# Opening of the PE program: bank for the conditioning-vector transpose, and warm-up matmuls moved onto the two banks of the modulation projection

A Trainium2 kernel in raw Bass, reviewed for correctness before it was run.

## The reference

~~~python
import jax, jax.numpy as jnp
from jax import lax
import numpy as np
D_MODEL = 1024
BATCH = 1
SEQ = 512
DEPTH = 1
DEC_BATCH = 1
DEC_SEQ = 1024
PAST_LEN = 128
D_MIX = D_MODEL
A_WIDTH = D_MIX // 2
B_WIDTH = D_MIX - A_WIDTH
CHUNK = 128
A_HEADS = 4
A_HEAD_DIM = A_WIDTH // A_HEADS
POOL_WINDOWS = (2, 4, 8, 16)
B_GROUPS = len(POOL_WINDOWS)
B_GROUP_DIM = B_WIDTH // B_GROUPS
N_GROUPS = 4
EXPERTS_PER_GROUP = 8
N_EXPERTS = N_GROUPS * EXPERTS_PER_GROUP
TOP_K = 2
D_EXPERT = D_MODEL // 2
ROW_BLOCK = 128
N_MOD = 6
LN_EPS = 1e-5
ALPHA = (2.0 * DEPTH) ** 0.25
BETA = (8.0 * DEPTH) ** -0.25
kernel_name = "hybrid_sgu_pool_hmoe_encoder"
def layer_norm(x, g, b):
    xf = x.astype(jnp.float32)
    mu = jnp.mean(xf, axis=-1, keepdims=True)
    xc = xf - mu
    var = jnp.mean(xc * xc, axis=-1, keepdims=True)
    return (xc * lax.rsqrt(var + LN_EPS) * g + b).astype(x.dtype)
def multiscale_pool(p):
    bsz, s, _ = p.shape
    pg = p.reshape(bsz, s, B_GROUPS, B_GROUP_DIM).astype(jnp.float32)
    cs = jnp.concatenate([jnp.zeros((bsz, 1, B_GROUPS, B_GROUP_DIM), jnp.float32),
                          jnp.cumsum(pg, axis=1)], axis=1)
    t = jnp.arange(s)
    outs = []
    for g, w in enumerate(POOL_WINDOWS):
        lo = jnp.clip(t - w // 2, 0, s)
        hi = jnp.clip(t + w // 2, 0, s)
        win_sum = cs[:, hi, g] - cs[:, lo, g]
        cnt = (hi - lo).astype(jnp.float32)[None, :, None]
        outs.append(win_sum / cnt - pg[:, :, g])
    return jnp.stack(outs, axis=2).astype(p.dtype)
def token_mixer(h, w_in, v_norm_g, v_norm_b, w_spatial, b_spatial, w_pool, pool_scale, w_out):
    bsz, s, _ = h.shape
    z = h @ w_in
    za = jax.nn.gelu(z[..., :2 * A_WIDTH])
    u = za[..., :A_WIDTH]
    v = layer_norm(za[..., A_WIDTH:], v_norm_g, v_norm_b)
    v = v.reshape(bsz, s // CHUNK, CHUNK, A_HEADS, A_HEAD_DIM)
    v = jnp.einsum('hqp,bnphc->bnqhc', w_spatial, v) + b_spatial.T[:, :, None]
    a_out = u * v.reshape(bsz, s, A_WIDTH)
    pooled = multiscale_pool(z[..., 2 * A_WIDTH:])
    b_out = jnp.einsum('bsgc,gcd->bsgd', pooled, w_pool).reshape(bsz, s, B_WIDTH) * pool_scale
    return jnp.concatenate([a_out, b_out], axis=-1) @ w_out
def grouped_experts(h, e_id, e_w, w_gate_up, w_down):
    t_tok, d = h.shape
    tk = t_tok * TOP_K
    flat_e = e_id.reshape(-1)
    flat_w = e_w.reshape(-1)
    order = jnp.argsort(flat_e)
    sorted_e = flat_e[order]
    sorted_tok = (order // TOP_K).astype(jnp.int32)
    sorted_w = flat_w[order].astype(h.dtype)
    counts = jnp.bincount(flat_e, length=N_EXPERTS)
    padded = (counts + ROW_BLOCK - 1) // ROW_BLOCK * ROW_BLOCK
    seg_start = jnp.cumsum(counts) - counts
    pad_end = jnp.cumsum(padded)
    pad_start = pad_end - padded
    dest = pad_start[sorted_e] + jnp.arange(tk) - seg_start[sorted_e]
    n_blocks = -(-(tk + N_EXPERTS * (ROW_BLOCK - 1)) // ROW_BLOCK)
    rows = n_blocks * ROW_BLOCK
    buf_tok = jnp.full((rows,), t_tok, jnp.int32).at[dest].set(sorted_tok)
    buf_w = jnp.zeros((rows,), h.dtype).at[dest].set(sorted_w)
    block_e = jnp.minimum(jnp.searchsorted(pad_end, jnp.arange(n_blocks) * ROW_BLOCK, side='right'),
                          N_EXPERTS - 1)
    h_pad = jnp.concatenate([h, jnp.zeros((1, d), h.dtype)], axis=0)
    def block_fn(args):
        tok, w, e = args
        xb = h_pad[tok]
        gu = xb @ w_gate_up[e]
        y = (jax.nn.silu(gu[:, :D_EXPERT]) * gu[:, D_EXPERT:]) @ w_down[e]
        return y * w[:, None]
    yb = lax.map(block_fn, (buf_tok.reshape(n_blocks, ROW_BLOCK),
                            buf_w.reshape(n_blocks, ROW_BLOCK), block_e))
    out = jnp.zeros((t_tok + 1, d), h.dtype).at[buf_tok].add(yb.reshape(rows, d))
    return out[:t_tok]
def hierarchical_moe(h, w_route_group, b_route_group, w_route_expert, b_route_expert, w_gate_up, w_down):
    t_tok = h.shape[0]
    g_logits = (h @ w_route_group).astype(jnp.float32) + b_route_group
    g_prob = jax.nn.softmax(g_logits, axis=-1)
    g_idx = jnp.argmax(g_logits, axis=-1)
    g_w = jnp.take_along_axis(g_prob, g_idx[:, None], axis=-1)[:, 0]
    e_logits = (h @ w_route_expert).astype(jnp.float32).reshape(t_tok, N_GROUPS, EXPERTS_PER_GROUP) + b_route_expert
    e_logits = jnp.take_along_axis(e_logits, g_idx[:, None, None], axis=1)[:, 0]
    top_v, top_j = lax.top_k(e_logits, TOP_K)
    e_w = jax.nn.softmax(top_v, axis=-1) * g_w[:, None]
    e_id = g_idx[:, None].astype(jnp.int32) * EXPERTS_PER_GROUP + top_j.astype(jnp.int32)
    return grouped_experts(h, e_id, e_w, w_gate_up, w_down)
def encoder_layer(x, c, w_ada, b_ada, w_in, v_norm_g, v_norm_b, w_spatial, b_spatial, w_pool, pool_scale,
                  w_out, ln1_g, ln1_b, w_route_group, b_route_group, w_route_expert, b_route_expert,
                  w_gate_up, w_down, ln2_g, ln2_b):
    bsz, s, d = x.shape
    mod = (jax.nn.silu(c) @ w_ada + b_ada).reshape(bsz, 1, N_MOD, d)
    sh1, sc1, g1, sh2, sc2, g2 = (mod[:, :, i] for i in range(N_MOD))
    h = x * (1 + sc1) + sh1
    mix = token_mixer(h, w_in, v_norm_g, v_norm_b, w_spatial, b_spatial, w_pool, pool_scale, w_out)
    x = layer_norm(ALPHA * x + g1 * mix, ln1_g, ln1_b)
    h = x * (1 + sc2) + sh2
    y = hierarchical_moe(h.reshape(bsz * s, d), w_route_group, b_route_group, w_route_expert,
                         b_route_expert, w_gate_up, w_down).reshape(bsz, s, d)
    return layer_norm(ALPHA * x + g2 * y, ln2_g, ln2_b)
def trunk(x, c, w_ada, b_ada, w_in, v_norm_g, v_norm_b, w_spatial, b_spatial, w_pool, pool_scale,
          w_out, ln1_g, ln1_b, w_route_group, b_route_group, w_route_expert, b_route_expert,
          w_gate_up, w_down, ln2_g, ln2_b):
    for l in range(DEPTH):
        x = encoder_layer(x, c, w_ada[l], b_ada[l], w_in[l], v_norm_g[l], v_norm_b[l], w_spatial[l],
                          b_spatial[l], w_pool[l], pool_scale[l], w_out[l], ln1_g[l], ln1_b[l],
                          w_route_group[l], b_route_group[l], w_route_expert[l], b_route_expert[l],
                          w_gate_up[l], w_down[l], ln2_g[l], ln2_b[l])
    return x
def setup_inputs(seed: int = 0) -> dict:
    key = jax.random.key(seed)
    ks = jax.random.split(key, 26)
    L = DEPTH
    def nrm(k, shape, s):
        return jax.random.normal(k, shape, jnp.float32) * s
    return {
        "x_prompt": nrm(ks[0], (BATCH, SEQ, D_MODEL), 1.0),
        "x_sample": nrm(ks[1], (DEC_BATCH, DEC_SEQ, D_MODEL), 1.0),
        "c_prompt": nrm(ks[2], (BATCH, D_MODEL), 1.0),
        "c_sample": nrm(ks[3], (DEC_BATCH, D_MODEL), 1.0),
        "w_ada": nrm(ks[4], (L, D_MODEL, N_MOD * D_MODEL), D_MODEL ** -0.5),
        "b_ada": nrm(ks[5], (L, N_MOD * D_MODEL), 0.02),
        "w_in": nrm(ks[6], (L, D_MODEL, 2 * A_WIDTH + B_WIDTH), D_MODEL ** -0.5),
        "v_norm_g": 1.0 + nrm(ks[7], (L, A_WIDTH), 0.02),
        "v_norm_b": nrm(ks[8], (L, A_WIDTH), 0.02),
        "w_spatial": nrm(ks[9], (L, A_HEADS, CHUNK, CHUNK), CHUNK ** -0.5),
        "b_spatial": 1.0 + nrm(ks[10], (L, A_HEADS, CHUNK), 0.1),
        "w_pool": nrm(ks[11], (L, B_GROUPS, B_GROUP_DIM, B_GROUP_DIM), B_GROUP_DIM ** -0.5),
        "pool_scale": 1.0 + nrm(ks[12], (L, B_WIDTH), 0.1),
        "w_out": nrm(ks[13], (L, D_MIX, D_MODEL), BETA * D_MIX ** -0.5),
        "ln1_g": 1.0 + nrm(ks[14], (L, D_MODEL), 0.02),
        "ln1_b": nrm(ks[15], (L, D_MODEL), 0.02),
        "w_route_group": nrm(ks[16], (L, D_MODEL, N_GROUPS), D_MODEL ** -0.5),
        "b_route_group": nrm(ks[17], (L, N_GROUPS), 0.01),
        "w_route_expert": nrm(ks[18], (L, D_MODEL, N_EXPERTS), D_MODEL ** -0.5),
        "b_route_expert": nrm(ks[19], (L, N_GROUPS, EXPERTS_PER_GROUP), 0.01),
        "w_gate_up": nrm(ks[20], (L, N_EXPERTS, D_MODEL, 2 * D_EXPERT), D_MODEL ** -0.5),
        "w_down": nrm(ks[21], (L, N_EXPERTS, D_EXPERT, D_MODEL), BETA * D_EXPERT ** -0.5),
        "ln2_g": 1.0 + nrm(ks[22], (L, D_MODEL), 0.02),
        "ln2_b": nrm(ks[23], (L, D_MODEL), 0.02),
    }
def reference(x_prompt, x_sample, c_prompt, c_sample, w_ada, b_ada, w_in, v_norm_g, v_norm_b, w_spatial,
              b_spatial, w_pool, pool_scale, w_out, ln1_g, ln1_b, w_route_group, b_route_group,
              w_route_expert, b_route_expert, w_gate_up, w_down, ln2_g, ln2_b):
    y_prompt = trunk(x_prompt, c_prompt, w_ada, b_ada, w_in, v_norm_g, v_norm_b, w_spatial, b_spatial,
                     w_pool, pool_scale, w_out, ln1_g, ln1_b, w_route_group, b_route_group,
                     w_route_expert, b_route_expert, w_gate_up, w_down, ln2_g, ln2_b)
    y_sample = trunk(x_sample, c_sample, w_ada, b_ada, w_in, v_norm_g, v_norm_b, w_spatial, b_spatial,
                     w_pool, pool_scale, w_out, ln1_g, ln1_b, w_route_group, b_route_group,
                     w_route_expert, b_route_expert, w_gate_up, w_down, ln2_g, ln2_b)
    return (y_prompt, y_sample)
_drawn_inputs = setup_inputs
def setup_inputs(seed=0):
    import zlib
    import numpy as np
    out = dict(_drawn_inputs(seed))
    spreads = {}
    factors = {'v_norm_g': 5.944,
     'v_norm_b': 8.0,
     'b_route_group': 20.694,
     'b_route_expert': 13.566,
     'ln2_g': 7.961,
     'ln2_b': 8.214,
     'b_spatial': 3.036,
     'pool_scale': 2.76}
    for name, (base, spread) in spreads.items():
        noise = np.random.default_rng([zlib.crc32(name.encode()), seed]).standard_normal(out[name].shape)
        drawn = base * np.exp(spread * noise) if base else spread * noise
        out[name] = __import__('jax').numpy.asarray(drawn.astype(out[name].dtype))
    for name, factor in factors.items():
        out[name] = (out[name] * factor).astype(out[name].dtype)
    return out
~~~

## The kernel before

This version read memory that it had not written, or went out of bounds:

~~~text
RuntimeError: Attempt to read data for psum tensor bank6 (id: 7) accessed memory that's partially uninitialized
~~~

Parts that the change does not touch are left out, as marked.

~~~python
from contextlib import ExitStack
import concourse.bass as bass
from concourse import mybir
F32 = mybir.dt.float32
F32R = mybir.dt.float32r
I32 = mybir.dt.int32
ACT = mybir.ActivationFunctionType
ALU = mybir.AluOpType
AX = mybir.AxisListType
P = 128
D = 1024
KD = D // P
SEQS = (512, 1024)
T = sum(SEQS)
NT = T // P
SEQ_TILES = ((0, SEQS[0] // P), (SEQS[0] // P, NT))
AW = D // 2
HEADS = 4
WINDOWS = (2, 4, 8, 16)
NG = 4
EPG = 8
NE = NG * EPG
DE = D // 2
KE = DE // P
NMOD = 6
EPS = 1e-5
ALPHA = 2.0 ** 0.25
PAIRS = 2 * T
MAXBLK = (PAIRS + NE * P) // P
TAB = MAXBLK + 2
EBLK = T // P
COLS = NE * EBLK
NO_ROW = 4096.0
FAR = 1e30
ROUND = float(3 * 2 ** 22 * P)
F_SLOTS = 4
F_BANKS = 4
GU_SLOTS = 7
DN_SLOTS = 4
ADA_N = 256
CB = 2 * KD
NCOL = CB + HEADS + len(WINDOWS)
PT = 2 * P
NP = T // PT
FIRST_PAIRS, LAST_PAIRS = (0, 2), (1, 5)
EDGE = 8
HALO = 16
PW = HALO + PT + EDGE
ADA0_SLOTS = 3
WIN_SLOTS = 3
N_OPEN = 2
POINTS = ((0, "k6"), (0, "k7"),
# ... lines 53 to 55 left out
POINT_BANK = {"k6": 6, "k7": 7, "u1": 2, "u3": 3, "p1": 4, "p3": 5}
POINT_ORDER = ("k6", "k7", "u1", "u3", "p1", "p3")
N_LATE = len(POINTS)
Z_AT = (1, 0, 2, 3, 4, 5)
PE_TILES = (NT - 4, NT - 3)
# ... lines 61 to 78 left out
def encoder(nc, ins, outs):
    ctx = ExitStack()
    with ctx:
        names = []
        def sem(name):
            names.append(name)
            return ctx.enter_context(nc.semaphore(name))
# ... lines 86 to 98 left out
        KB = 1024
# ... lines 100 to 144 left out
        KEPT0 = r.at
        ident = r.take("ident", [P, P])
        half_neg = r.take("half_neg", [P, 1])
        c_cols = r.take("c_cols", [P, KD, 2])
# ... lines 149 to 171 left out
        c_in = r.take("c_in", [2 * KD, P])
        c_act = r.take("c_act", [2 * KD, P])
        col_rows = r.take("col_rows", [NCOL, P])
        cols = r.take("cols", [P, NCOL])
# ... lines 176 to 316 left out
        ps = [ctx.enter_context(nc.psum_tensor(f"bank{b}", [P, 512], F32)) for b in range(8)]
        mod_d = nc.dram_tensor("mod_rows", (2, NMOD * D), F32).ap()
        h2_d = nc.dram_tensor("h2_rows", (1 + T, D), F32).ap()
        x1_d = nc.dram_tensor("x1_rows", (T, D), F32).ap()
        y_d = nc.dram_tensor("y_rows", (PAIRS, D), F32).ap()
# ... lines 322 to 332 left out
        S = {n: sem(n) for n in (
            "c_loaded rows_loaded small_loaded sp_rows_loaded wsp_loaded ident_made c_silu cT_made c_ready mod_init"
            " colsT_made cols_ready wspT_made wspT_ready rowsum_made rowsum_ready off_made off_ready"
            " edge_iota spl_ones"
# ... lines 337 to 573 left out
                    load_x1(2 * t + 1)
        @block.gpsimd
        def _(pool):
            st = Steps(pool, S["pool_steps"], S["pool_carrier"])
            st.done(pool.memset(ident[:], 0.0))
            st.sync()
            nc.gpsimd.affine_select(out=ident[:], in_=ident[:], compare_op=ALU.not_equal, fill=1.0, base=0,
                                    pattern=[[-1, P]], channel_multiplier=1).then_inc(S["ident_made"], 1)
            st.done(pool.memset(half_neg[:], -0.5))
            nc.gpsimd.iota(edge_i[:], pattern=[[1, EDGE]], base=0, channel_multiplier=0,
                           allow_small_or_imprecise_dtypes=True).then_inc(S["edge_iota"], 1)
            pool.wait_ge(S["ada_made"], KD + N_OPEN)
            pool.memset(sp_l[:], 1.0).then_inc(S["spl_ones"], 1)
            def power(t):
                pool.wait_ge(S["v_stats"], t + 1)
                nc.gpsimd.tensor_tensor(v_rstd[:], v_mv[:, 1:2], half_neg[:], ALU.pow).then_inc(S["v_rs"], 1)
            def add_rows(i, where):
                if (i, where) in POINTS:
                    n = POINTS.index((i, where))
                    c = 2 * D + n * ADA_N
                    pool.wait_ge(S["late_row"], n + 1)
                    if n >= 2:
                        pool.wait_ge(S[f"rows_added{n % 2}"], 64 * (n // 2))
                    rows, w = (open_rows if n < N_OPEN else late_rows)[n % 2], ADA_N // 4
                    for j in range(4):
                        nc.gpsimd.dma_start(mod_d[:, c + j * w:c + (j + 1) * w], rows[32 * j:32 * j + 2, :], accum_op=ALU.add).then_inc(S[f"rows_added{n % 2}"], 16)
            def routing_consts():
                pool.wait_ge(S["z2_l_made"], 2)
                pool.memset(ones[:], 1.0).then_inc(S["rt_consts"], 1)
                pool.memset(earlier[:, 0, :], 0.0).then_inc(S["rt_consts"], 1)
                st.done(pool.memset(tri[:], 1.0))
                st.sync()
                nc.gpsimd.affine_select(out=tri[:], in_=tri[:], compare_op=ALU.is_gt, fill=0.0, base=0,
                                        pattern=[[1, P]], channel_multiplier=-1).then_inc(S["rt_consts"], 1)
                for dst, pattern, at, step in ((iota_c[:], [[-1, P]], 0, 0), (iota_b[:], [[P, COLS]], 0, 0), (iota_p[:], [[0, 1]], 0, 1), (tiles128[:], [[P, EBLK]], 0, 0),
                                               (rev[:], [[-1, NE]], NE, 0), (first_row[:], [[T, NE]], 0, 0),
                                               (vals[:, 0, :], [[P, NT]], 1, 1), (vals[:, 1, :], [[-P, NT]], -1, -1)):
                    nc.gpsimd.iota(dst, pattern=pattern, base=at, channel_multiplier=step,
                                   allow_small_or_imprecise_dtypes=True).then_inc(S["rt_consts"], 1)
            pool.wait_ge(S["mod_init"], 32)
            add_rows(0, "k6")
            add_rows(0, "k7")
            power(0)
            power(1)
            for i in range(1, NP):
                for where in ("u1", "u3", "p1", "p3"):
                    add_rows(i, where)
                if i == NP - 1:
                    routing_consts()
                power(2 * i)
                power(2 * i + 1)
            def rstd_of(t):
                pool.wait_ge(S["var_ready"], t + 1)
                nc.gpsimd.tensor_tensor(rstd[:], mv[:, 1:2], half_neg[:], ALU.pow).then_inc(S["rstd_ready"], 1)
            for t in range(NT):
                rstd_of(t)
            pool.wait_ge(S["tab_ready"], 1)
            pool.wait_ge(S["h2_stored"], 16 * NT)
            pool.wait_ge(S["x1_ready"], NT)
            def column(i):
                return pool.value_load(block_c[0:1, bass.ds(i, 1)], min_val=0, max_val=COLS - 1)
            def gather(i, first=False):
                if not first:
                    pool.wait_ge(S["gathered"], 16 * i)
                    pool.wait_ge(S["xgT_made"], i)
                nc.gpsimd.tensor_copy(g_idx[:], table_g[:, bass.ds(0 if first else column(i), 1)]).then_inc(S["idx_ready"], 1)
                pool.wait_ge(S["idx_ready"], i + 1)
                pool.sem_inc(S["pool_carrier"], 1)
                nc.gpsimd.indirect_dma_start(out=xg[:], out_offset=None, in_=h2_d,
                                             in_offset=bass.IndirectOffsetOnAxis(ap=g_idx[:, 0:1], axis=0)).then_inc(S["gathered"], 16)
            def clear_last():
                pool.wait_ge(S["tab_ready"], 2)
                st.done(nc.gpsimd.tensor_copy(s_idx[:], table_s[:, bass.ds(column(last_block), 1)]))
                st.sync()
                nc.gpsimd.indirect_dma_start(out=y_d, out_offset=bass.IndirectOffsetOnAxis(ap=s_idx[:, 0:1], axis=0),
                                             in_=y_sb[:], in_offset=None, bounds_check=PAIRS - 1,
                                             oob_is_err=False).then_inc(S["y_scattered"], 16)
            def scatter(i):
                pool.wait_ge(S["y_scattered"], 16 * i + 16)
                nc.gpsimd.tensor_copy(s_idx[:], table_s[:, bass.ds(column(i), 1)]).then_inc(S["y_idx"], 1)
                pool.wait_ge(S["y_idx"], i + 1)
                pool.wait_ge(S["y_ready"], i + 2)
                pool.sem_inc(S["pool_carrier"], 1)
                nc.gpsimd.indirect_dma_start(out=y_d, out_offset=bass.IndirectOffsetOnAxis(ap=s_idx[:, 0:1], axis=0),
                                             in_=y_sb[:], in_offset=None, bounds_check=PAIRS - 1,
                                             oob_is_err=False).then_inc(S["y_scattered"], 16)
            gather(0, first=True)
            pool.wait_ge(S["g2_row"], 2)
            nc.gpsimd.dma_start(mod_d[:, 5 * D:], g2_rows[:], accum_op=ALU.add).then_inc(S["g2_added"], 16)
            st.done(pool.memset(y_sb[:], 0.0))
            pool.wait_ge(S["eid_ready"], 1)
            n_blocks = pool.value_load(block_n[0:1, 0:1], min_val=NE, max_val=MAXBLK)
            last_block = pool.value_load(block_n[0:1, 1:2], min_val=NE - 1, max_val=MAXBLK - 1)
            gather(1)
            gather(2)
            gather(3)
            clear_last()
            scatter(0)
            with pool.Fori(2, n_blocks) as i:
                gather(i + 2)
                scatter(i - 1)
            nc.gpsimd.iota(iota_t[:], pattern=[[1, T]], base=0, channel_multiplier=0,
                           allow_small_or_imprecise_dtypes=True).then_inc(S["rt_consts"], 1)
            pool.wait_ge(S["gathered"], 16 * (n_blocks + 2))
            pool.sem_inc(S["pool_carrier"], 1)
            for t in range(NT):
                pool.wait_ge(S["f_stats"], 2 * t + 2)
                st.done(nc.gpsimd.tensor_scalar(f_varr[:, t:t + 1], f_sqsum[:, t:t + 1], 1.0 / D, EPS, ALU.mult, ALU.add))
                st.sync()
                nc.gpsimd.tensor_tensor(f_rstd[:, t:t + 1], f_varr[:, t:t + 1], half_neg[:], ALU.pow).then_inc(S["f_rstd_made"], 1)
        @block.scalar
        def _(act):
            act.wait_ge(S["c_loaded"], 32)
            nc.scalar.activation(c_act[:], c_in[:], ACT.Silu).then_inc(S["c_silu"], 1)
            act.wait_ge(S["cT_made"], 1)
            c_ps = ps[6][:, 0:2 * KD].rearrange("p (s k) -> p k s", s=2)
            nc.scalar.activation(c_cols[:], c_ps, ACT.Copy).then_inc(S["c_ready"], 1)
            def copy_x0(b):
                first = 1 if b % 2 == 0 else 0
                nc.scalar.activation(h_raw[0][:, 4 * (b % 2) + first:4 * (b % 2) + 4, b // 2 * P:(b // 2 + 1) * P],
                                     ps[b][:, first * P:].rearrange("p (k m) -> p k m", k=4 - first), ACT.Copy).then_inc(S["x0_ready"], 1)
            def high_h(t):
                half = slice(t % 2 * P, (t % 2 + 1) * P)
                act.wait_ge(S["h_ready"], t - 1)
                nc.scalar.activation(hT_h[t // 2 % 2][:, :, half], h_raw[t // 2 % 2][:, :, half], ACT.Copy).then_inc(S["hT_h_made"], 1)
            def mod_row_out(k):
                act.wait_ge(S["ada_made"], k + 1)
                if k >= 2:
                    act.wait_ge(S["mod_cols"], k - 1)
                nc.scalar.activation(mod_rows[k % 2][0:98, :], ps[6 + k % 2][0:98, 0:ADA_N // 4], ACT.Copy).then_inc(S["mod_row"], 1)
            def high_win(k):
                act.wait_ge(win_loaded[k % WIN_SLOTS], 16 * (k // WIN_SLOTS + 1))
                for part in ((slice(0, AW), slice(AW, 3 * AW)) if k == 0 else (slice(0, 3 * AW),)):
                    nc.scalar.activation(win_h[:, k, part], win_raw[k % WIN_SLOTS][:, part], ACT.Copy).then_inc(S["win_h_made"], 1)
            def k_high(k):
                act.wait_ge(S["k_mod"], k + 1)
                nc.scalar.activation(hT_h[0][:, k, :], h_raw[0][:, k, :], ACT.Copy).then_inc(S["k_high"], 1)
            def open_row(n):
                act.wait_ge(S["ada_made"], KD + n + 1)
                nc.scalar.activation(open_rows[n][0:98, :], ps[6 + n][0:98, 0:ADA_N // 4], ACT.Copy).then_inc(S["late_row"], 1)
            mod_row_out(0)
            act.wait_ge(S["colsT_made"], 1)
            nc.scalar.activation(cols[:], ps[7][:, 0:NCOL], ACT.Copy).then_inc(S["cols_ready"], 1)
            high_win(0)
            act.wait_ge(S["xT_made"], 2)
            copy_x0(1)
            copy_x0(3)
            k_high(0)
            act.wait_ge(S["x0_used"], 3)
            copy_x0(0)
            copy_x0(2)
            high_win(1)
            mod_row_out(1)
            high_win(2)
            for k in range(1, KD):
                k_high(k)
                if k + 1 < KD:
                    mod_row_out(k + 1)
                else:
                    open_row(0)
                if k + 2 < KD:
                    high_win(k + 2)
            def row_out(i, where):
                if (i, where) in POINTS:
                    n = POINTS.index((i, where))
                    act.wait_ge(S["late_made"], n - N_OPEN + 1)
                    if n >= N_OPEN + 2:
                        act.wait_ge(S[f"rows_added{n % 2}"], 64 * (n // 2))
                    nc.scalar.activation(late_rows[n % 2][0:98, :], ps[POINT_BANK[where]][0:98, 0:ADA_N // 4], ACT.Copy).then_inc(S["late_row"], 1)
            def gelu_u(i, b):
                act.wait_ge(S["u_made"], 2 * i + b + 1)
                nc.scalar.activation(z2T[:, Z_AT[i], 2 * b:2 * b + 2, :], ps[b][:].rearrange("p (k m) -> p k m", k=2), ACT.Gelu_apprx_tanh).then_inc(S["u_gelu"], 1)
            def gelu_v(t):
                act.wait_ge(S["v_made"], t + 1)
                if t >= 2:
                    act.wait_ge(S["a_ready"], t // 2)
                nc.scalar.activation(v_sb[:, t % 2, :], ps[4 + t % 2][:], ACT.Gelu_apprx_tanh).then_inc(S["v_gelu"], 1)
            def copy_p(i, b):
                act.wait_ge(S["p_made"], 2 * i + b + 1)
                act.wait_ge(S["p_kept"], i)
                nc.scalar.activation(pbuf[:, 2 * b:2 * b + 2, HALO:HALO + PT], ps[2 + b][:].rearrange("p (k m) -> p k m", k=2), ACT.Copy).then_inc(S["p_copied"], 1)
            def high_z(t, s, pair):
                if not (isinstance(t, int) and t < 2):
                    act.wait_ge(S["mix_made"], t - 1)
                nc.scalar.activation(z2_h[s][:], z_cols(pair, s), ACT.Copy).then_inc(S["z2_h_made"], 1)
            def high_wout(b):
                for j in range(KD // 2):
                    act.wait_ge(wout_loaded[j], 16 * (b + 1))
                    nc.scalar.activation(wout_h[:, 2 * j:2 * j + 2, 2 * b, :], wout_raw[:, 2 * j:2 * j + 2, 2 * b, :], ACT.Copy).then_inc(S["wout_h_made"], 1)
            high_h(2)
            high_h(3)
            gelu_u(0, 0)
            gelu_u(0, 1)
            open_row(1)
            gelu_v(0)
            gelu_v(1)
            copy_p(0, 0)
            copy_p(0, 1)
            act.wait_ge(S["wspT_made"], 1)
            nc.scalar.activation(w_spT[:], ps[4][:].rearrange("p (h q) -> p h q", h=HEADS), ACT.Copy).then_inc(S["wspT_ready"], 1)
            act.wait_ge(S["rowsum_made"], 1)
            nc.scalar.activation(sp_r[0:1, :], ps[5][0:1, :], ACT.Copy, scale=-2.0).then_inc(S["rowsum_ready"], 1)
            for i in range(1, NP):
                if i == NP - 1:
                    for p in range(2):
                        act.wait_ge(S[f"rows_added{p}"], 64 * (N_LATE // 2))
                gelu_u(i, 0)
                row_out(i, "u1")
                if i == 1:
                    act.wait_ge(S["off_made"], 1)
                    nc.scalar.activation(s_off[:], ps[4][:].rearrange("p (h q) -> p h q", h=HEADS), ACT.Copy).then_inc(S["off_ready"], 1)
                gelu_u(i, 1)
                row_out(i, "u3")
                if i == NP - 1:
                    act.wait_ge(S["v_made"], NT - 2)
                    act.wait_ge(S["b_copied"], 2)
                    act.wait_ge(S["fb_copied"], 1)
                    high_z(0, 0, 0)
                    high_z(1, 1, 0)
                copy_p(i, 0)
                row_out(i, "p1")
                if i < NP - 1:
                    high_h(2 * i + 2)
                else:
                    high_wout(0)
                copy_p(i, 1)
                row_out(i, "p3")
                if i < NP - 1:
                    high_h(2 * i + 3)
                gelu_v(2 * i)
                if i == NP - 1:
# ... lines 805 to 901 left out
            for t in range(NT):
                for c in range(2):
                    last = nc.scalar.activation(diag[:, c, t, :], ident[:], ACT.Copy, scale=wts[:, c, t:t + 1])
            last.then_inc(S["w_act"], 1)
            act.wait_ge(S["list_dve"], 8)
# ... lines 907 to 919 left out
            for t in range(NT):
# ... lines 921 to 927 left out
                if t - 1 in PE_TILES:
                    act.wait_ge(S["f_rstd_made"], t)
                    nc.scalar.activation(diag_r[:, PE_TILES.index(t - 1), :], ident[:], ACT.Copy, scale=f_rstd[:, t - 1:t]).then_inc(S["f_diag"], 1)
                if t - 2 in PE_TILES:
                    f_copy(t - 2)
# ... lines 933 to 939 left out
        def _(dve):
# ... lines 941 to 1166 left out
            def select(j):
                a, b = 2 * j, 2 * j + 2
                G, E = logits[:, a:b, 0:NG], logits[:, a:b, NG:NG + NE]
# ... lines 1170 to 1371 left out
                dve.wait_ge(S["f_stats"], 2 * t + 2)
                nv.scalar_tensor_tensor(fin[t][:], fin[t][:], f_mean[:, t:t + 1], ln2_g[:], ALU.add, ALU.mult).then_inc(S["f_gained"], 1)
            def f_scale(t, lo=0, hi=D):
                dve.wait_ge(S["f_gained"], t + 1)
                dve.wait_ge(S["f_rstd_made"], t + 1)
                nv.scalar_tensor_tensor(fin[t][:, lo:hi], fin[t][:, lo:hi], f_rstd[:, t:t + 1], ln2_b[:, lo:hi], ALU.mult, ALU.add).then_inc(S["f_ready"], 1)
            for t in range(NT):
                f_residual(t)
                if t >= 1:
                    f_gain(t - 1)
                if t >= 2 and t - 2 not in PE_TILES:
                    f_scale(t - 2)
            f_scale(NT - 2)
            f_gain(NT - 1)
            for b in range(2):
                f_scale(NT - 1, 512 * b, 512 * (b + 1))
        @block.tensor
        def _(pe):
            mm = nc.tensor.matmul
            def warm(bank, n):
                for _ in range(n):
                    mm(ps[bank][:, 0:P], ident[:], ident[:], start=True, stop=True)
            def three(out, lh, ll, rh, rl, start, stop):
                mm(out, lh, rh, start=start, stop=False)
                mm(out, lh, rl, start=False, stop=False)
                return mm(out, ll, rh, start=False, stop=stop)
            def transposes(t, banks, x):
                for k in range(KD):
                    last = nc.tensor.transpose(ps[banks + k // 4][:, (k % 4) * P:(k % 4 + 1) * P], x[:, k * P:(k + 1) * P], ident[:])
                last.then_inc(S["xT_made"], 1)
            def chunk(bank, j, part, k, s, start, stop):
                out, c = ps[bank + j // 2][:, j % 2 * PT:(j % 2 + 1) * PT], slice(part * AW + j * P, part * AW + (j + 1) * P)
                mm(out, win_h[:, k, c], hT_h[s][:, k, :], start=start, stop=False)
                mm(out, win_h[:, k, c], hT_l[s][:, k, :], start=False, stop=False)
                return mm(out, win_l[:, k, c], hT_h[s][:, k, :], start=False, stop=stop)
            def v_part(half, k, s, start, stop):
                c, m = slice(AW, 2 * AW), slice(half * P, (half + 1) * P)
                return three(ps[4 + half][:], hT_h[s][:, k, m], hT_l[s][:, k, m], win_h[:, k, c], win_l[:, k, c], start, stop)
            def ada0_mm(k):
                if k == 1:
                    pe.wait_ge(S["cols_ready"], 1)
                if k >= 2:
                    pe.wait_ge(S["k_low"], k - 1)
                if k == KD + 1:
                    pe.wait_ge(S["h_ready"], 2)
                slot, w = k % ADA0_SLOTS, ADA_N // 4
                if k == 0:
                    pe.wait_ge(S["ada_first"], 16)
                pe.wait_ge(ada_loaded[slot], 32 * (k // ADA0_SLOTS + 1) - (16 if slot == 0 else 0))
                for kk in range(KD):
                    for j in range(4):
                        last = mm(ps[6 + k % 2][32 * j:32 * j + 2, 0:w], c_cols[:, kk, :], ada0_raw[slot][:, kk, j * w:(j + 1) * w],
                                  start=kk == 0, stop=kk == KD - 1)
                last.then_inc(S["ada_made"], 1)
            def mod_columns(k):
                pe.wait_ge(S["mod_row"], k + 1)
                for j in range(4):
                    q = slice(32 * j, 32 * j + 2)
                    last = mm(ps[6 + k % 2][j % 2 * 64:(j % 2 + 1) * 64, j // 2 * 2:j // 2 * 2 + 2], mod_rows[k % 2][q, :], ident[q, q], start=True, stop=True)
                last.then_inc(S["mod_cols"], 1)
            def next_pair(k, bank):
                if k == 0:
                    pe.wait_ge(S["x_loaded"], 64)
                for a, x in enumerate((xs, xs_b)):
                    last = nc.tensor.transpose(ps[bank][:, PT + a * P:PT + (a + 1) * P], x[:, k * P:(k + 1) * P], ident[:])
                if k >= KD - 2:
                    last.then_inc(S["xT_made"], 1)
            def late_mm(i, where):
                if (i, where) in POINTS:
                    n = POINTS.index((i, where))
                    slot, w = late_slot(n), ADA_N // 4
                    pe.wait_ge(ada_loaded[1 + slot], 96 + 16 * sum(late_slot(m) == slot for m in range(N_OPEN, n + 1)))
                    for kk in range(KD):
                        for j in range(4):
                            last = mm(ps[POINT_BANK[where]][32 * j:32 * j + 2, 0:w], c_cols[:, kk, :], ada_raw[slot][:, kk, j * w:(j + 1) * w],
                                      start=kk == 0, stop=kk == KD - 1)
                    last.then_inc(S["late_made"], 1)
            def spatial(i):
                pe.wait_ge(S["v_normed"], 2 * i + 2)
                for h in range(HEADS):
                    for a in range(2):
                        c = h % 2 * PT + a * P
                        last = mm(ps[4 + h // 2][:, c:c + P], v_sb[:, a, h * P:(h + 1) * P], w_spT[:, h, :], start=True, stop=True)
                last.then_inc(S["s_made"], 1)
            def spatial_weights(j):
                if j == 0:
                    pe.wait_ge(S["wsp_loaded"], 16)
                    pe.wait_ge(S["v_gelu"], 2)
                    for h in range(HEADS):
                        last = nc.tensor.transpose(ps[4][:, h * P:(h + 1) * P], w_spT[:, h, :], ident[:])
                    last.then_inc(S["wspT_made"], 1)
                elif j == 1:
                    pe.wait_ge(S["wspT_ready"], 1)
                    mm(ps[5][0:1, :], half_neg[:], w_spT[:].rearrange("p h q -> p (h q)"), start=True, stop=True).then_inc(S["rowsum_made"], 1)
                elif j == 2:
                    pe.wait_ge(S["rowsum_ready"], 1)
                    pe.wait_ge(S["sp_rows_loaded"], 32)
                    for h in range(HEADS):
                        last = mm(ps[4][:, h * P:(h + 1) * P], sp_l[:, h * P:(h + 1) * P], sp_r[:, h * P:(h + 1) * P], start=True, stop=True)
                    last.then_inc(S["off_made"], 1)
                else:
                    pe.wait_ge(S["off_ready"], 1)
            def w_pool_mm(i):
                pe.wait_ge(S["pooled"], i + 1)
                lo = pooled_from(i)
                for g, w in enumerate(WINDOWS):
                    c = g % 2 * PT + EDGE
                    last = mm(ps[6 + g // 2][:, c + lo:c + PT - EDGE], w_pool[:, g, :], abuf[:, g, lo + HALO - w // 2:PT - EDGE + HALO - w // 2], start=True, stop=True)
                last.then_inc(S["b_made"], 1)
            def edge_mm(bank):
                for g, w in enumerate(WINDOWS):
                    last = mm(ps[bank][:, g * EDGE:(g + 1) * EDGE], w_pool[:, g, :], abuf[:, g, PT - EDGE + HALO - w // 2:PT + HALO - w // 2], start=True, stop=True)
                last.then_inc(S["fb_made"], 1)
            pe.wait_ge(S["ident_made"], 1)
            pe.wait_ge(S["c_silu"], 1)
            nc.tensor.transpose(ps[6][:, 0:2 * KD], c_act[:], ident[0:2 * KD, 0:2 * KD]).then_inc(S["cT_made"], 1)
            warm(5, 17)
            pe.wait_ge(S["c_ready"], 1)
            ada0_mm(0)
            pe.wait_ge(S["x_loaded"], 32)
            transposes(0, 0, xs)
            pe.wait_ge(S["rows_loaded"], 48)
            nc.tensor.transpose(ps[7][:, 0:NCOL], col_rows[:], ident[0:NCOL, 0:NCOL]).then_inc(S["colsT_made"], 1)
            transposes(1, 2, xs_b)
            mod_columns(0)
            for k in range(KD):
                pe.wait_ge(S["k_low"], k + 1)
                if k > 0:
                    pe.wait_ge(S["win_l_made"], k + 1)
                first, end = k == 0, k == KD - 1
                if first:
                    pe.wait_ge(S["x0_ready"], 3)
                for j in range(4):
                    last = chunk(0, j, 0, k, 0, first and j % 2 == 0, end and j % 2 == 1)
                    if end and j % 2:
                        last.then_inc(S["u_made"], 1)
                if 1 <= k < KD - 1:
                    pe.wait_ge(S["mod_row"], k + 2)
                    next_pair(k - 1, 6 + (k + 1) % 2)
                    mod_columns(k + 1)
                elif end:
                    pe.wait_ge(S["late_row"], 1)
                    next_pair(KD - 2, 6)
                    next_pair(KD - 1, 7)
                if first:
                    pe.wait_ge(S["win_l_made"], 1)
                for half in range(2):
                    last = v_part(half, k, 0, first, end)
                    if end:
                        last.then_inc(S["v_made"], 1)
                if first:
                    pe.wait_ge(S["x0_ready"], 4)
                for j in range(4):
                    last = chunk(2, j, 2, k, 0, first and j % 2 == 0, end and j % 2 == 1)
                    if end and j % 2:
                        last.then_inc(S["p_made"], 1)
                if k == 0:
                    ada0_mm(1)
                    mod_columns(1)
                ada0_mm(k + 2)
            for i in range(1, NP):
                s = i % 2
                pe.wait_ge(S["hT_l_made"], 2 * i)
                for b in range(2):
                    pe.wait_ge(S["u_gelu"], 2 * i - 1 + b)
                    if i == 3 and b == 0:
                        pe.wait_ge(S["fb_copied"], 1)
                    for j in (2 * b, 2 * b + 1):
                        for k in range(KD):
                            last = chunk(0, j, 0, k, s, k == 0, k == KD - 1)
                        if j % 2 == 1:
                            last.then_inc(S["u_made"], 1)
                        if i == 1:
                            spatial_weights(j)
                    pe.wait_ge(S["p_copied"], 2 * i)
                    late_mm(i, ("u1", "u3")[b])
                spatial(i - 1)
                pe.wait_ge(S["h_ready"], 2 * i)
                if i == 1:
                    pe.wait_ge(S["small_loaded"], 96)
                w_pool_mm(i - 1)
                if i - 1 in LAST_PAIRS:
                    pe.wait_ge(S["u_gelu"], 2 * i + 1)
                    edge_mm(0)
                pe.wait_ge(S["late_row"], late_by(i, "u3"))
                for b in range(2):
                    for j in (2 * b, 2 * b + 1):
                        for k in range(KD):
                            last = chunk(2, j, 2, k, s, k == 0, k == KD - 1)
                    last.then_inc(S["p_made"], 1)
                    pe.wait_ge(S["a_ready"], i)
                    late_mm(i, ("p1", "p3")[b])
                    if i < NP - 1:
                        t = 2 * i + 2 + b
                        pe.wait_ge(S["x_loaded"], 16 * (t + 1))
                        if b == 0:
                            pe.wait_ge(S["b_copied"], i)
                        else:
                            pe.wait_ge(S["h_ready"], t - 2)
                        transposes(t, 6, xs)
                for half in range(2):
                    pe.wait_ge(S["late_row"], late_by(i, ("p1", "p3")[half]))
                    for k in range(KD):
                        last = v_part(half, k, s, k == 0, k == KD - 1)
                    last.then_inc(S["v_made"], 1)
            def h2_transposes(t):
                pe.wait_ge(S["h2_ready"], t + 1)
                if not (isinstance(t, int) and t == 0):
                    pe.wait_ge(S["h2T_copied"], t)
                if t >= 3 and t % 2 == 1:
                    pe.wait_ge(S["rank_read"], (t - 1) // 2)
                for k in range(KD):
                    last = nc.tensor.transpose(ps[4 + k // 4][:, (k % 4) * P:(k % 4 + 1) * P], h2[:, k * P:(k + 1) * P], ident[:])
                last.then_inc(S["h2T_made"], 1)
            def mix_half(t, b, first=False):
                s = t % 2
                if b == 0:
                    pe.wait_ge(S["z2_l_made"], t + 1)
                    if t >= 2:
                        pe.wait_ge(S["res_ready"], t - 1)
                for k in range(KD):
                    if first:
                        pe.wait_ge(S["wout_l_made"], KD // 2 * b + k // 2 + 1)
                    last = three(ps[2 * s + b][:], z2_h[s][:, k, :], z2_l[s][:, k, :], wout_h[:, k, 2 * b, :], wout_l[:, k, 2 * b, :], k == 0, k == KD - 1)
                if b == 1:
                    last.then_inc(S["mix_made"], 1)
            def route(t):
                pe.wait_ge(S["h2T_copied"], t + 1)
                if 1 <= t < NT - 1:
                    pe.wait_ge(S["logit_read"], t)
                for k in range(KD):
                    last = mm(ps[5 if t == NT - 1 else 6][:, 0:NG + NE], h2T[:, k, :], router_w[:, k, :], start=k == 0, stop=k == KD - 1)
# ... lines 1604 to 1667 left out
            for v in range(2):
                last = mm(ps[5][0:1, v * TAB:(v + 1) * TAB], e_col[:, v:v + 1], ident[0:TAB, 0:TAB], start=True, stop=True)
            last.then_inc(S["list_pe"], 1)
            g2_part(13, 16)
            def x_transposes(i):
# ... lines 1673 to 1675 left out
                for k in range(KD):
                    last = nc.tensor.transpose(ps[2 + k // 4][:, (k % 4) * P:(k % 4 + 1) * P], xg[:, k * P:(k + 1) * P], ident[:])
                last.then_inc(S["xgT_made"], 1)
            def gate_up(i, e):
# ... lines 1680 to 1693 left out
            def a_transposes_e(i):
# ... lines 1695 to 1697 left out
                for k in range(KE):
                    last = nc.tensor.transpose(ps[4][:, k * P:(k + 1) * P], act_s[:, k * P:(k + 1) * P], ident[:])
                last.then_inc(S["aT_e_made"], 1)
            def down(i, e, halves=range(2)):
# ... lines 1702 to 1730 left out
            x_transposes(0)
            warm(6, 10)
            pe.wait_ge(S["eid_ready"], 1)
            n_blocks = pe.value_load(block_n[0:1, 0:1], min_val=NE, max_val=MAXBLK)
# ... lines 1735 to 1745 left out
            pe.wait_ge(S["list_dve"], 5)
            nc.tensor.transpose(ps[7][:, 0:P], row_sel[:], ident[:]).then_inc(S["list_pe"], 1)
            down(last_block, NE - 1, (1,))
            pe.wait_ge(S["list_dve"], 7)
# ... lines 1750 to 1774 left out
INPUTS = ["x_prompt", "x_sample", "c_prompt", "c_sample", "w_ada", "b_ada", "w_in", "v_norm_g", "v_norm_b",
          "w_spatial", "b_spatial", "w_pool", "pool_scale", "w_out", "ln1_g", "ln1_b", "w_route_group",
          "b_route_group", "w_route_expert", "b_route_expert", "w_gate_up", "w_down", "ln2_g", "ln2_b"]
OUTPUTS = [(1, 512, D), (1, 1024, D)]
def kernel(**inputs):
# ... lines 1780 to 1784 left out
    for name in INPUTS:
        a = np.ascontiguousarray(inputs[name])
        arrays[f"in_{name}"] = a
        ins[name] = nc.dram_tensor(f"in_{name}", a.shape, mybir.dt.from_np(a.dtype), kind="ExternalInput").ap()
    outs = [nc.dram_tensor(f"out_{i}", shape, F32, kind="ExternalOutput").ap() for i, shape in enumerate(OUTPUTS)]
# ... lines 1790 to 1793 left out
~~~

## The change

The first modulation chunks are computed as four two-row products at partitions 0, 32, 64 and 96 of bank 6 or 7, and ScalarE evacuates them with one copy of partitions 0 to 97. The change gives every element under that copy a finite value first, by aiming the PE warm-up matmuls at banks 6 and 7 in place of bank 5. The transpose of the activated conditioning vector moves from bank 6 to bank 4, so that warming can run while ScalarE still reads it. The warm-up stays about the same length, sixteen matmuls against seventeen.

~~~diff
--- before.py
+++ after.py
@@ -685,9 +685,9 @@
         def _(act):
             act.wait_ge(S["c_loaded"], 32)
             nc.scalar.activation(c_act[:], c_in[:], ACT.Silu).then_inc(S["c_silu"], 1)
             act.wait_ge(S["cT_made"], 1)
-            c_ps = ps[6][:, 0:2 * KD].rearrange("p (s k) -> p k s", s=2)
+            c_ps = ps[4][:, 0:2 * KD].rearrange("p (s k) -> p k s", s=2)
             nc.scalar.activation(c_cols[:], c_ps, ACT.Copy).then_inc(S["c_ready"], 1)
             def copy_x0(b):
                 first = 1 if b % 2 == 0 else 0
                 nc.scalar.activation(h_raw[0][:, 4 * (b % 2) + first:4 * (b % 2) + 4, b // 2 * P:(b // 2 + 1) * P],
@@ -1483,10 +1483,11 @@
                     last = mm(ps[bank][:, g * EDGE:(g + 1) * EDGE], w_pool[:, g, :], abuf[:, g, PT - EDGE + HALO - w // 2:PT + HALO - w // 2], start=True, stop=True)
                 last.then_inc(S["fb_made"], 1)
             pe.wait_ge(S["ident_made"], 1)
             pe.wait_ge(S["c_silu"], 1)
-            nc.tensor.transpose(ps[6][:, 0:2 * KD], c_act[:], ident[0:2 * KD, 0:2 * KD]).then_inc(S["cT_made"], 1)
-            warm(5, 17)
+            nc.tensor.transpose(ps[4][:, 0:2 * KD], c_act[:], ident[0:2 * KD, 0:2 * KD]).then_inc(S["cT_made"], 1)
+            warm(6, 8)
+            warm(7, 8)
             pe.wait_ge(S["c_ready"], 1)
             ada0_mm(0)
             pe.wait_ge(S["x_loaded"], 32)
             transposes(0, 0, xs)
~~~

## The check

The check is the build for the chip, then a run in the instruction-level simulator with its race detector on. The run must end, and the outputs must be finite and agree with the reference within bounds. The ways it can end:

A. it passes
B. a data race: two accesses to the same memory (SBUF, PSUM or DRAM) that nothing orders, a PSUM bank conflict among them
C. a semaphore race: a wait that different increments can meet, or an increment or clear that is not ordered with a wait and can change what the wait sees
D. deadlock or hang: instructions wait on each other for ever, whether the build finds the cycle, the simulator stops, or the run times out
E. NaN or inf turns up in an output or on the way
F. wrong values: finite, but they differ from the reference by more than the check allows
G. a read of memory that was never written or still holds another tile's data, or an access out of bounds
H. the build refuses the kernel: no space, an operand or instruction that the hardware rules do not allow, or a check of the builder such as low-precision accumulation
I. the chip stops the program with an error

## The review, before the run

**The earlier failure.** `mod_row_out(0)` reads `ps[6 + k % 2][0:98, 0:ADA_N // 4]`, which is partitions 0–97 and columns 0–63. `ada0_mm` writes only partitions `32 * j:32 * j + 2`. The old transpose had filled only columns 0–15 of bank 6, so columns 16–63 between the two-row strips were never written. That matches the message about bank 6.

**Coverage now.** `warm(6, 8)` and `warm(7, 8)` each write `ps[bank][:, 0:P]`, all 128 partitions by 128 columns. That covers 98 by 64 in both banks. `ada0_mm(0)` uses bank 6 and `ada0_mm(1)` uses bank 7, so both parities are covered, and so are the two `open_row` reads. The later `start=True` clears written-bits but not data, as the Trainium skill's PSUM page states. The kernel already depends on this, since four transposes share a bank before one wide read.

**Late rows.** `row_out` makes the same 98-partition read in banks 2 to 5. Banks 2 and 3 hold full `chunk(2, ...)` results, and banks 4 and 5 hold full `spatial` results. Safe. Only the strip rows are used later, by `mod_rows[k % 2][q, :]` and `rows[32 * j:32 * j + 2, :]`.

**Bank 4.** PE writes columns 0–15 and increments `cT_made`. ScalarE waits for it, reads `ps[4]` and increments `c_ready`. The next visible writer of bank 4 is `v_part(0, 0, ...)`, behind `pe.wait_ge(S["c_ready"], 1)`. Writer and reader were moved together. Safe.

**Bank conflict during warm-up.** ScalarE reads bank 4 while PE writes banks 6 and 7. No visible reader of 6 or 7 is active yet. Safe.

**Warm-up against its successors.** `ada0_mm(0)`, the `colsT` transpose and `ada0_mm(1)` follow on the same in-order PE. The first ScalarE read of bank 6 waits on `ada_made`, and that of bank 7 on `colsT_made`; both increments come after the warm-ups. Safe.

**Bank 5.** It loses its warm-up. Its first visible user is `v_part(1, 0, ...)` with `start` true over all 512 columns. Safe.

**Accumulation.** The four `j` groups in `ada0_mm` are open together in one bank, each with its own `start`. Their outputs lie in four different quadrants, so no start clears another group's bits. Where these groups write, the warm-up's ones are overwritten at `kk == 0`. Safe.

**Counts.** The change adds and removes no increment. Per point, four DMAs add 64 to `rows_added`, and the visible waits use `64 * (n // 2)` and `64 * (N_LATE // 2)`. Slots 1 and 2 each take three opening chunks at 32, which gives the 96 in `late_mm`. `mod_rows` is reused only after `mod_cols` reaches `k - 1`. Consistent.

**Least trust.** The previous run stopped before `mod_columns(0)`, so that run exercised nothing after that point. There `j = 0` and `j = 2` use operands at partitions 0 and 64, hence different PE row tiles. Both write partitions 0–63 of one bank, in columns 0–1 and 2–3.

The skill's PSUM page reports that different row tiles writing one bank and quadrant together collide on silicon, silently at one or two columns. No semaphore separates these two matmuls. The columns are disjoint and PE issues in order, so a simulator that runs PE matmuls in order gives correct values. A detector that models row-tile concurrency would flag it.

The DVE readers of banks 6 and 7 and the SP loads of `mod_d` are not shown, so their waits could not be checked.

**Build.** The shapes are the same kinds as before, with only bank numbers and repeat counts changed. The earlier version already built and reached the simulator.

Chances: A 65%, B 11%, C 3%, D 4%, E 2%, F 5%, G 7%, H 2%, I 1%.

Forecast: A.

## The result

The version failed with a data race.

~~~text
PsumBankConflict: PSUM bank conflict (core 0): PE WRITE(bank6) and the earlier PE WRITE(bank6) both use PSUM bank 6, partitions 0-31, and nothing orders them: the earlier instruction is PE instruction #67 and engine PE is only synchronized with PE instructions through #49. PSUM collision: two Tensor Engine matmuls from different row tiles (stationary operands at SBUF partitions 0 and 64, tiling mode 32x64) write the same PSUM bank quadrant (partitions 0-63 and 0-63) without ordering. The PE array runs different row tiles of one tiling mode concurrently; on trn2 this is NRT error 1004 (PSUM_COLLISION) at 4 or more fp32 columns per matmul and silently wrong sums at 1-2 columns. Order the two with a semaphore wait, or put them on different banks. (neuron-cc's scheduler fences such pairs, in a pass concourse does not run; Tile serializes the accesses to each PSUM bank.)
Prior Instruction I-4173 :  PE Matmult wait:S[mod_row]>=1 out=[dt.float32@bank6_set:[[512, 64], [1, 2]]] in=[dt.float32@ident_82_set:[[128, 2], [1, 2]], dt.float32@mod_rows0_101_set:[[64, 2], [1, 64]]] start_tensor_calc=True stop_tensor_calc=True tile_size=(32, 64) tile_position=(0, 0) 
Current Instruction I-4175 :  PE Matmult out=[dt.float32@bank6_set+2:[[512, 64], [1, 2]]] in=[dt.float32@ident_82_set+8256:[[128, 2], [1, 2]], dt.float32@mod_rows0_101_set+4096:[[64, 2], [1, 64]]] start_tensor_calc=True stop_tensor_calc=True tile_size=(32, 64) tile_position=(64, 0) 
~~~

## The repair

A later version passed the same check. Against the failing version:

~~~diff
--- before.py
+++ after.py
@@ -1419,21 +1419,21 @@
                     pe.wait_ge(S["ada_first"], 16)
                 pe.wait_ge(ada_loaded[slot], 32 * (k // ADA0_SLOTS + 1) - (16 if slot == 0 else 0))
                 for kk in range(KD):
                     for j in range(4):
                         last = mm(ps[6 + k % 2][32 * j:32 * j + 2, 0:w], c_cols[:, kk, :], ada0_raw[slot][:, kk, j * w:(j + 1) * w],
                                   start=kk == 0, stop=kk == KD - 1)
                 last.then_inc(S["ada_made"], 1)
             def mod_columns(k):
                 pe.wait_ge(S["mod_row"], k + 1)
-                for j in range(4):
-                    q = slice(32 * j, 32 * j + 2)
-                    last = mm(ps[6 + k % 2][j % 2 * 64:(j % 2 + 1) * 64, j // 2 * 2:j // 2 * 2 + 2], mod_rows[k % 2][q, :], ident[q, q], start=True, stop=True)
+                for a in range(2):
+                    pick_rows = ident[0:98, :].rearrange("p (c a m) -> p a c m", c=2, a=2)[:, a, :, 0:2]
+                    last = mm(ps[6 + k % 2][64 * a:64 * (a + 1), 0:4], mod_rows[k % 2][0:98, :], pick_rows, start=True, stop=True)
                 last.then_inc(S["mod_cols"], 1)
             def next_pair(k, bank):
                 if k == 0:
                     pe.wait_ge(S["x_loaded"], 64)
                 for a, x in enumerate((xs, xs_b)):
                     last = nc.tensor.transpose(ps[bank][:, PT + a * P:PT + (a + 1) * P], x[:, k * P:(k + 1) * P], ident[:])
                 if k >= KD - 2:
                     last.then_inc(S["xT_made"], 1)
             def late_mm(i, where):
~~~

## Why

**The fault.** It lies in `mod_columns(k)`, which the change did not touch:

`last = mm(ps[6 + k % 2][j % 2 * 64:(j % 2 + 1) * 64, j // 2 * 2:j // 2 * 2 + 2], mod_rows[k % 2][q, :], ident[q, q], start=True, stop=True)`

Here `q = slice(32 * j, 32 * j + 2)`, so the four products take their operands from partitions 0, 32, 64 and 96. Those are four row tiles of the PE array. The outputs for k = 0, all in bank 6, are:

- j = 0: row tile 0, partitions 0–63, columns 0–1
- j = 1: row tile 32, partitions 64–127, columns 0–1
- j = 2: row tile 64, partitions 0–63, columns 2–3
- j = 3: row tile 96, partitions 64–127, columns 2–3

So j = 0 and j = 2 write the same bank and quadrants from different row tiles, and so do j = 1 and j = 3. Only the last product increments a semaphore, and the only wait, on `mod_row`, comes before the loop. Nothing orders the four among themselves. Disjoint columns do not help, because the rule goes by bank and quadrant.

**The message.** The offsets identify the pair. The current instruction reads `mod_rows` at +4096 = 64 × 64 and `ident` at +8256 = 64 × 128 + 64, and writes bank 6 at +2. That is j = 2. The earlier one has offset 0 and `wait:S[mod_row]>=1`, so it is j = 0 of k = 0.

The PE numbers agree. The transpose is #1, the sixteen warm-ups are #2–17, and the 32 matmuls of `ada0_mm(0)` are #18–49. Eight x transposes are #50–57, `colsT` is #58, eight more transposes are #59–66, and j = 0 is #67. PE is synchronized through #49 because ScalarE waited for `ada_made` before it incremented `mod_row`.

**Why it appears now.** The previous version held the same lines. `mod_columns(0)` cannot start until `mod_row_out(0)` has incremented `mod_row`, and the uninitialised read of bank 6 fits that copy. With `warm(6, 8)` in place the copy went through, and PE reached the next fault. The bank and warm-up edits exposed the race; they did not cause it.

**The repair.** Two matmuls replace four. Each takes `mod_rows[k % 2][0:98, :]` as stationary operand, so both start at partition 0 and contract over 98 partitions. `pick_rows` keeps identity columns 64c + 32a and 64c + 32a + 1 for c = 0, 1. Output column 2c + s is therefore row 64c + 32a + s. With j = a + 2c that is row 32j + s, as before. Matmul a = 0 writes partitions 0–63 and a = 1 writes 64–127, so each quadrant has one writer and there are no longer different row tiles. This is a cure and does not merely quiet the checker.

The repair now contracts over the gap rows as well, multiplying them by zero. They must be finite, so the warm-ups of banks 6 and 7 matter to it. The move of the `c_act` transpose to bank 4 has nothing to do with the race.

**Not settled.** The run stopped at the first pair, so the failing version's j = 1 with j = 3, and all later k, were never reached. A wait between the pairs, or a second bank, follows from the tool's advice but was not run.

## On a chip

Yes, harm is likely: each matmul here has two columns, the size at which the Trainium skill's PSUM page reports silently wrong sums, with no error, when different row tiles of one tiling mode write one bank and quadrant. The modulation columns would then be wrong without any status to show it. That page does not say whether disjoint columns escape in the row-tile case, and this kernel was not run on a chip.

## The review in hindsight

The review named the cause exactly under "Least trust": j = 0 and j = 2 on different row tiles, the same partitions 0–63 of one bank, and "No semaphore separates these two matmuls." It even wrote "A detector that models row-tile concurrency would flag it." Yet it gave B 11% and forecast A.

The step that went wrong is resting the forecast on "The columns are disjoint and PE issues in order, so a simulator that runs PE matmuls in order gives correct values." As a statement about values it may hold, but it lets issue order stand in for ordering, although the check runs with a race detector. It also lets disjoint columns count, when the rule it had just cited goes by bank and quadrant.

Its "Bank conflict during warm-up" line looked at PE against readers during the warm-up, and not at PE against PE. It had also noted that the previous run stopped before `mod_columns(0)`, so no earlier run spoke for it. An open suspicion with a documented rule behind it and no line of code to close it should have carried the forecast.

The coverage, bank 4 and semaphore-count checks are not contradicted by anything in the runs.

## What to carry to other kernels

When small matmuls take operands from different start partitions, list for each its row tile, bank and output quadrants. Two of one tiling mode that share a bank and quadrant from different row tiles need a wait or an explicit drain between them, different banks or quadrants, or operands brought to one row tile; issue order on PE and disjoint columns do not count. A fix for an early stop lets the run go further, so read the code just past that stop as if it had never been checked. If the row pieces can be picked by one contraction against selected identity columns, the row tiles disappear, but the rows multiplied by zero must then be finite.
